# A change to a kernel

A Trainium2 kernel in raw Bass. Each change is traced through the code before it is run; then its result is given, and at the end why.

## The inputs

From the reference program:

~~~python
D_MODEL = 1024
BATCH = 1
SEQ = 1024
DEPTH = 1
DEC_BATCH = 8
DEC_SEQ = 1
PAST_LEN = 8192
PAGE_SIZE = 128
NSA_HEADS = 8
NSA_KV_HEADS = 2
NSA_HPG = NSA_HEADS // NSA_KV_HEADS
HEAD_DIM = 64
NSA_WIDTH = NSA_HEADS * HEAD_DIM
CMP_BLOCK = 32
CMP_STRIDE = 16
CMP_HID = 256
SEL_BLOCK = 64
SEL_TOPN = 16
WINDOW = 512
Q_BLOCK = 64
MLSTM_HEADS = 4
MLSTM_DK = 128
MLSTM_DV = 128
MLSTM_WIDTH = MLSTM_HEADS * MLSTM_DV
MLSTM_CHUNK = 64
FFN_HIDDEN = ((8 * D_MODEL + 3 * 256 - 1) // (3 * 256)) * 256
REL_BUCKETS = 32
REL_MAX_DIST = 1024
N_KV_GROUPS = 6
OFF_QA = 0
OFF_KVA = OFF_QA + NSA_WIDTH
OFF_GA = OFF_KVA + N_KV_GROUPS * NSA_KV_HEADS * HEAD_DIM
OFF_QB = OFF_GA + 3 * NSA_HEADS
OFF_KB = OFF_QB + MLSTM_HEADS * MLSTM_DK
OFF_VB = OFF_KB + MLSTM_HEADS * MLSTM_DK
OFF_IFB = OFF_VB + MLSTM_WIDTH
OFF_OB = OFF_IFB + 2 * MLSTM_HEADS
OFF_MG = OFF_OB + MLSTM_WIDTH
N_IN = OFF_MG + 2 * D_MODEL
NEG = -1e30
BIG = 1e9
EPS = 1e-6
~~~

The reference program's inputs, by name, type and shape:

~~~text
x_prompt: float32 [1, 1024, 1024]
x_sample: float32 [8, 1, 1024]
c_prompt: float32 [1, 1024]
c_sample: float32 [8, 1024]
cache_nsa_kv: float32 [1, 640, 128, 4, 2, 64]
cache_nsa_win: float32 [1, 8, 512, 2, 2, 64]
state_mlstm_C: float32 [1, 8, 4, 128, 128]
state_mlstm_n: float32 [1, 8, 4, 128]
state_mlstm_m: float32 [1, 8, 4]
page_table: int32 [8, 64]
rel_bias: float32 [32, 8]
w_ada: float32 [1, 1024, 6144]
b_ada: float32 [1, 6144]
norm_mix_g: float32 [1, 1024]
norm_ffn_g: float32 [1, 1024]
w_in: float32 [1, 1024, 5408]
mlstm_gate_b: float32 [1, 8]
cmp_pe: float32 [1, 2, 32, 64]
cmp_w1: float32 [1, 2, 32, 64, 256]
cmp_w2: float32 [1, 2, 256, 64]
mlstm_norm_g: float32 [1, 512]
w_branch_a: float32 [1, 512, 1024]
w_branch_b: float32 [1, 512, 1024]
w_out: float32 [1, 1024, 1024]
w_ffn_in: float32 [1, 1024, 5632]
w_ffn_out: float32 [1, 2816, 1024]
w_ada_final: float32 [1024, 2048]
b_ada_final: float32 [2048]
norm_final_g: float32 [1024]
~~~

## The kernel

This version passes the check below. Parts that the changes do not touch are left out, as marked.

~~~python
from contextlib import ExitStack
import numpy as np
import concourse.bass as bass
from concourse import mybir
F32 = mybir.dt.float32
F32R = mybir.dt.float32r
I32 = mybir.dt.int32
U32 = mybir.dt.uint32
ALU = mybir.AluOpType
ACT = mybir.ActivationFunctionType
AX = mybir.AxisListType
P = 128
D = 1024
T = 1024
B = 8
# ... lines 16 to 18 left out
GT = TT // 3
NG = 3
H = 8
G = 2
HD = 64
PAST = 8192
# ... lines 25 to 27 left out
STRIDE = 16
NPIECE = PAST // STRIDE
# ... lines 30 to 35 left out
MH = 4
MD = 128
FF = 2816
NBUCKET = 32
# ... lines 40 to 47 left out
NEG = -1e30
FLOOR = -1e20
EPS = 1e-6
BUCKET_START = [*range(16), 16, 21, 27, 35, 46, 59, 77, 99, 128, 166, 216, 280, 363, 470, 609, 790]
NREV = 8320
NFWD = 1152
# ... lines 54 to 56 left out
class Chain:
    def __init__(self, eng, sem, base=0):
        self.eng, self.sem, self.base, self.n, self.per = eng, sem, base, 0, None
    def start(self, i, per):
        self.i, self.per, self.n = i, per, 0
    def step(self, ins):
        ins.then_inc(self.sem, 1)
        self.n += 1
    def link(self, ins):
        self.step(ins)
        if self.per is None:
            self.eng.wait_ge(self.sem, self.base + self.n)
        else:
            self.eng.wait_ge(self.sem, self.i * self.per + self.base + self.n)
    def done(self):
        assert self.per == self.n, (self.per, self.n)
class Core:
    def __init__(self, nc, ins, outs):
        self.nc, self.i, self.o = nc, ins, outs
        self.ctx = ExitStack()
        self.stage_sems = []
    def sem(self, name, start=0):
        s = self.nc.alloc_semaphore(name=name)
        if start:
            self.nc.gpsimd.sem_inc(s, start)
        self.stage_sems.append(s)
        return s
# ... lines 84 to 89 left out
    def sb(self, name, shape, dt=F32, ctx=None):
        return (ctx or self.ctx).enter_context(self.nc.sbuf_tensor(name, shape, dt))
    def ps(self, name, shape):
        return self.ctx.enter_context(self.nc.psum_tensor(name, shape, F32))
    def dram(self, name, shape, dt=F32):
        return self.nc.dram_tensor(name, shape, dt).ap()
def shared_buffers(k):
    k.bank = [k.ps(f"bank{n}", [P, 512]) for n in range(8)]
    k.ident = k.sb("ident", [P, P])
    k.ones = k.sb("ones", [P, P])
    k.vecT = k.sb("vecT", [P, NVEC])
    k.modT = k.sb("modT", [P, 64, 9])
    k.modA = k.sb("modA", [P, 3, DK, 9])
    k.bias_cmp = k.sb("bias_cmp", [64, 512])
    k.bias_win = k.sb("bias_win", [64, 512])
# ... lines 105 to 107 left out
    k.biasfwd_d = k.dram("biasfwd_d", (H, NFWD))
    k.biasrev_d = k.dram("biasrev_d", (B * H, NREV))
# ... lines 110 to 116 left out
def cache_compress(k):
# ... lines 118 to 120 left out
    HP = NPIECE // 2
# ... lines 122 to 136 left out
    s_wa, s_ad, s_ads, s_adT, s_mod, s_modA = (k.sem(f"s_c_{x}") for x in ("wa", "ad", "ads", "adT", "mod", "modA"))
# ... lines 138 to 141 left out
        crow, adas = scratch[0:9, :], scratch[:, 0:512]
# ... lines 143 to 154 left out
        hs = k.sb("chs", [P, 2, G, NPIECE], ctx=ctx)
# ... lines 156 to 244 left out
            def modulation(m):
                pe.wait_ge(s_wa, 16 * (m + 1))
                for half in range(2):
                    for q in range(4):
                        mm = pe.matmul(k.bank[7][32 * q:32 * q + 32, :], cT[:, 4 * half + q, :], wada[:, 4 * half + q, :],
                                       start=(half == 0), stop=(half == 1))
                mm.then_inc(s_ad, 1)
# ... lines 252 to 541 left out
def norm(k, tag, src, n, dst, keep=None, load=None, rest=None):
    nc = k.nc
    shift = (0, 24, 48)[n]
    s_sq, s_sum, s_ms, s_rt, s_rstd = (k.sem(f"{x}_{tag}") for x in ("s_sq", "s_sum", "s_ms", "s_rt", "s_rstd"))
# ... lines 546 to 548 left out
    with ExitStack() as ctx:
        sq = k.sb(f"sq_{tag}", [P, 4, GT], ctx=ctx)
# ... lines 551 to 568 left out
        def squares(eng, g, odd, sem):
            if load is not None:
                eng.wait_ge(s_load[g], 16)
            for c in range(odd, DK, 2):
                f = g * DK + c
                x = src[:, c, GT * g:GT * g + GT]
                if f >= 4:
                    eng.wait_ge(s_sum, f - 3)
                ins = eng.tensor_tensor(sq[:, f % 4, :], x, x, ALU.mult) if odd else eng.activation(sq[:, f % 4, :], x, ACT.Square)
                ins.then_inc(sem, 1)
        @block.scalar
        def _(act):
# ... lines 581 to 583 left out
            def scale(g):
                w = GT if g < NG - 1 else T - GT * (NG - 1)
                for c in range(DK):
                    f = g * DK + c
                    act.wait_ge(s_mul, f + 1)
                    act.activation(dst[:, c, GT * g:GT * g + w], tmp[:, f % 4, 0:w], ACT.Identity, scale=k.modA[:, n, c, 0:1],
                                   bias=k.modT[:, shift + c, 0:1]).then_inc(s_out, 1)
            def scale_round(g):
                w = GT if g < NG - 1 else T - GT * (NG - 1)
                for c in range(DK + 1):
                    f = g * DK + c
                    if c < DK:
                        act.wait_ge(s_mul, f + 1)
                        act.activation(tmp[:, f % 4, 0:w], tmp[:, f % 4, 0:w], ACT.Identity, scale=k.modA[:, n, c, 0:1],
                                       bias=k.modT[:, shift + c, 0:1]).then_inc(s_out, 1)
# ... lines 599 to 603 left out
            if rest is not None:
                scale = scale_round
# ... lines 606 to 675 left out
def mlstm_project(k):
# ... lines 677 to 679 left out
    s_w, s_gb = [k.sem(f"s_mw{j}") for j in range(2)], k.sem("s_gb")
# ... lines 681 to 683 left out
    with ExitStack() as ctx:
# ... lines 685 to 719 left out
        def _(pe):
# ... lines 721 to 732 left out
            def turn(r):
# ... lines 734 to 741 left out
                else:
                    mm = pe.transpose(b[0:m, 0:32], smT[:, tokens(ti)], k.ident[0:32, 0:32])
# ... lines 744 to 757 left out
            pe.matmul(k.bank[0][:, 0:8], k.ones[0:1, :], gb[0:1, :], start=True, stop=True).then_inc(s_gbb, 1)
        @block.scalar
        def _(act):
            def round_w(u):
                act.wait_ge(s_w[u % 2], 16 * (u // 2 + 1) + (16 if u == 12 else 0))
# ... lines 763 to 765 left out
                act.activation(wH[:, u % 2, :, 0:n], w[:, u % 2, :, 0:n], ACT.Copy).then_inc(s_wh, 1)
            round_w(0)
            round_w(1)
            for u in range(NU):
                for g in range(NG):
                    t = slice(GT * g, GT * g + GT)
                    dst = (k.qbT[:, u % 4, t], k.kbT[:, u % 4, t], vT[:, u % 4, t], smT[:, t])[u // 4]
                    act.wait_ge(s_fill, NG * u + g + 1)
                    act.activation(dst, k.bank[(NG * u + g) % 4][0:width(u), 0:GT], ACT.Copy,
                                   scale=float(MD) ** -0.5 if u // 4 == 1 else 1.0).then_inc(s_ev, 1)
# ... lines 776 to 778 left out
        def _(dve):
            def rest_w(u):
                n = width(u)
                dve.wait_ge(s_wh, u + 1)
                dve.tensor_tensor(wL[:, u % 2, :, 0:n], w[:, u % 2, :, 0:n], wH[:, u % 2, :, 0:n], ALU.subtract).then_inc(s_wl, 1)
            def keep(r):
# ... lines 785 to 787 left out
                if kind == 0:
                    dst = k.kb[:, ti, :] if ti < NTI else k.kb_s[:, :]
                elif kind == 1:
                    dst = k.vb[:, ti, :, 0:MD] if ti < NTI else k.vb_s[:, :, 0:MD]
# ... lines 792 to 796 left out
            dve.memset(k.vb[:, :, :, MD:MD + 1], 1.0).then_inc(s_one, 1)
            dve.memset(k.vb_s[:, :, MD:MD + 1], 1.0).then_inc(s_one, 1)
# ... lines 799 to 801 left out
                    for r in range(3):
                        keep(r)
            rest_w(12)
            for r in range(3, 27):
                keep(r)
            dve.wait_ge(s_gbb, 1)
            dve.tensor_copy(gbb[:, :], k.bank[0][:, 0:8]).then_inc(s_gbs, 1)
            dve.wait_ge(s_gbs, 1)
            dve.wait_ge(s_trs, 27)
            dve.tensor_tensor(k.small[:, :, 24:32], k.small[:, :, 24:32], gbb[:, :].unsqueeze(1).to_broadcast([P, NTI, 8]), ALU.add).then_inc(s_add, 1)
# ... lines 812 to 822 stand in the diff
    NC = T // P
    W = MD + 1
    wada_v = k.i["w_ada"][0].rearrange("(k p) n -> p k n", p=P)
    wfin_v = k.i["w_ada_final"].rearrange("(k p) n -> p k n", p=P)
    with ExitStack() as ctx:
        adas = k.sb("madas", [P, 512], ctx=ctx)
        wada = k.sb("mwada", [P, 2, DK, 512], ctx=ctx)
        tab = k.sb("tab", [64, NBUCKET], ctx=ctx)
        rev = k.sb("rev", [64, NREV], ctx=ctx)
        fwd = k.sb("fwd", [H, NFWD], ctx=ctx)
        tri = k.sb("tri", [P, P], ctx=ctx)
        low = k.sb("low", [P, P], ctx=ctx)
        g1 = k.sb("mg1", [P, NC, MH], ctx=ctx)
        g2 = k.sb("mg2", [P, NC, MH], ctx=ctx)
        lf = k.sb("lf", [P, NC, MH], ctx=ctx)
        bc = k.sb("bcum", [P, NC, MH], ctx=ctx)
# ... lines 839 to 868 stand in the diff
            pool.affine_select(out=tri[:, :], in_=tri[:, :], compare_op=ALU.is_ge, fill=0.0, base=0,
# ... lines 870 to 889 stand in the diff
            dve.tensor_scalar(g2[:, :, :], f, 0.0, None, ALU.min).then_inc(s_lf, 1)
            dve.wait_ge(s_e, 2)
            dve.wait_ge(s_lf, 1)
            dve.tensor_tensor(lf[:, :, :], g2[:, :, :], g1[:, :, :], ALU.subtract).then_inc(s_lf, 1)
            dve.wait_ge(s_bc, 1)
# ... lines 895 to 1007 stand in the diff
            pe.wait_ge(s_tri, 4)
            pe.matmul(k.bank[0][:, 0:NC * MH], tri[:, :], lf[:, :, :].rearrange("p c h -> p (c h)"), start=True, stop=True)
            pe.matmul(k.bank[1][:, 0:NC * MH], k.ones[:, :], lf[:, :, :].rearrange("p c h -> p (c h)"), start=True, stop=True).then_inc(s_bc, 1)
            pe.wait_ge(s_lf, 4)
            def modulation(m):
                pe.wait_ge(s_wa[m % 2], 16 * (m // 2 + 1))
                if m:
                    pe.wait_ge(s_mod, m)
                for half in range(2):
                    for q in range(4):
                        mm = pe.matmul(k.bank[7][32 * q:32 * q + 32, :], k.cT[:, 4 * half + q, :], wada[:, m % 2, 4 * half + q, :],
                                       start=(half == 0), stop=(half == 1))
                mm.then_inc(s_ad, 1)
            def modulation_turn(m):
                pe.wait_ge(s_ads, m + 1)
# ... lines 1023 to 1062 stand in the diff
        @block.sync
        def _(sp):
            for m in range(NC):
                if m >= 2:
# ... lines 1067 to 1087 stand in the diff
def mlstm_decode(k):
    nc = k.nc
    W = MD + 1
    BH = B * MH
    s_in, s_chain, s_e, s_bcp, s_bcs, s_km, s_U, s_C = (k.sem(f"s_d_{x}") for x in ("in", "chain", "e", "bcp", "bcs", "km", "U", "C"))
    s_nT, s_h, s_sum, s_rt, s_st, s_nrow = (k.sem(f"s_d_{x}") for x in ("nT", "h", "sum", "rt", "st", "nrow"))
    with ExitStack() as ctx:
        C = k.sb("Cs", [P, BH, W], ctx=ctx)
        n0 = k.sb("n0", [BH, P], ctx=ctx)
        nrow = k.sb("nrow", [BH, P], ctx=ctx)
# ... lines 1098 to 1102 left out
        ein = k.sb("dein", [B, 3, MH], ctx=ctx)
# ... lines 1104 to 1108 left out
        hT = k.sb("dhT", [P, MH, B], ctx=ctx)
# ... lines 1110 to 1113 left out
        i_, f = k.small_s[:, 24:28], k.small_s[:, 28:32]
        @block.sync
        def _(sp):
            sp.dma_start(m0[:, :], k.i["state_mlstm_m"][0]).then_inc(s_in, 16)
            sp.dma_start(n0[:, :], k.i["state_mlstm_n"][0].rearrange("b h d -> (b h) d")).then_inc(s_in, 16)
            sp.dma_start(C[:, :, 0:MD], k.i["state_mlstm_C"][0].rearrange("b h d e -> d (b h) e")).then_inc(s_in, 16)
            sp.wait_ge(s_C, 2 + len(groups))
            sp.dma_start(k.o["C_sample"][0].rearrange("b h d e -> d (b h) e"), C[:, :, 0:MD]).then_inc(s_st, 16)
            sp.wait_ge(s_chain, 4)
            sp.dma_start(k.o["m_sample"][0], mm_[:, :]).then_inc(s_st, 16)
            sp.wait_ge(s_nrow, 1)
            sp.dma_start(k.o["n_sample"][0].rearrange("b h d -> (b h) d"), nrow[:, :]).then_inc(s_st, 16)
            sp.wait_ge(s_st, 48)
        @block.vector
        def _(dve):
            ch = Chain(dve, s_chain)
            ch.link(dve.scalar_tensor_tensor(out=g1[:, :], in0=f, scalar=-1.0, in1=f, op0=ALU.mult, op1=ALU.max))
            dve.wait_ge(s_e, 2)
            dve.wait_ge(s_in, 48)
            ch.link(dve.scalar_tensor_tensor(out=g2[:, :], in0=f, scalar=0.0, in1=g1[:, :], op0=ALU.min, op1=ALU.subtract))
            ch.link(dve.tensor_tensor(g2[:, :], g2[:, :], m0[:, :], ALU.add))
            ch.link(dve.tensor_tensor(mm_[:, :], g2[:, :], i_, ALU.max))
            ch.link(dve.tensor_tensor(ein[:, 0], g2[:, :], mm_[:, :], ALU.subtract))
            ch.link(dve.tensor_scalar(ein[:, 1], mm_[:, :], -1.0, None, ALU.mult))
            ch.link(dve.tensor_tensor(ein[:, 2], i_, mm_[:, :], ALU.subtract))
            dve.wait_ge(s_e, 3)
            ch.link(dve.tensor_tensor(dg[:, :, :, :], k.ident[0:B, 0:B].unsqueeze(1).unsqueeze(3).to_broadcast([B, 2, B, MH]),
                                      ein[:, 0:2].unsqueeze(2).to_broadcast([B, 2, B, MH]), ALU.mult))
            ch.link(dve.tensor_tensor(kws[:, :].rearrange("b (h d) -> b h d", h=MH), k.kb_s[:, :].rearrange("b (h d) -> b h d", h=MH),
                                      ein[:, 2].unsqueeze(2).to_broadcast([B, MH, MD]), ALU.mult))
            for b in range(B):
                dve.tensor_scalar(km[:, b, :], kws[:, :], k.ident[0:B, b:b + 1], None, ALU.mult).then_inc(s_km, 1)
# ... lines 1146 to 1148 left out
            dve.tensor_copy(C[:, :, MD:W], k.bank[6][:, 0:BH].unsqueeze(2)).then_inc(s_C, 1)
            dve.wait_ge(s_bcs, 1)
            dve.wait_ge(s_C, 1)
            dve.tensor_tensor(C[:, :, :], C[:, :, :], wb[:, 0].unsqueeze(2).to_broadcast([P, BH, W]), ALU.mult).then_inc(s_C, 1)
            dve.wait_ge(s_C, 2)
            for n, (a, w) in enumerate(groups):
                dve.wait_ge(s_U, n + 1)
                dve.tensor_tensor(C[:, a:a + w, :], C[:, a:a + w, :],
                                  k.bank[n % 6][:, 0:w * W].rearrange("p (n e) -> p n e", n=w), ALU.add).then_inc(s_C, 1)
            dve.wait_ge(s_C, 2 + len(groups))
# ... lines 1159 to 1161 left out
            den = k.bank[1][:, 0:BH].rearrange("p (h b) -> p h b", h=MH)
# ... lines 1163 to 1173 left out
            dve.wait_ge(s_rt, 1)
# ... lines 1175 to 1180 left out
        def _(act):
            act.wait_ge(s_chain, 1)
            act.activation(g1[:, :], g1[:, :], ACT.Exp, scale=-1.0).then_inc(s_e, 1)
# ... lines 1184 to 1216 left out
def nsa_project(k):
# ... lines 1218 to 1220 left out
    s_w, s_wh, s_wl = [k.sem(f"s_n_w{j}") for j in range(2)], k.sem("s_n_wh"), k.sem("s_n_wl")
    s_fill, s_ev, s_tr, s_trs, s_out = (k.sem(f"s_n_{x}") for x in ("fill", "ev", "tr", "trs", "out"))
    s_gate, s_qs, s_u = k.sem("s_n_gate"), k.sem("s_n_qs"), [k.sem(f"s_n_u{g}") for g in range(NG)]
    with ExitStack() as ctx:
# ... lines 1225 to 1294 left out
        def _(act):
# ... lines 1296 to 1303 left out
            for u in range(NU):
                for g in range(NG):
                    t = slice(GT * g, GT * g + GT)
                    act.wait_ge(s_fill, NG * u + g + 1)
                    act.activation(k.qT[:, u, t] if u < 4 else kvT[:, u - 4, t], k.bank[(NG * u + g) % 4][:, 0:GT], ACT.Copy,
                                   scale=float(HD) ** -0.5 if u < 4 else 1.0).then_inc(s_ev, 1)
# ... lines 1310 to 1327 left out
def prompt_compress(k):
# ... lines 1329 to 1334 left out
    s_q0, s_qp, s_pt, s_gt, s_st, s_sig = (k.sem(f"s_ds_{x}") for x in ("q0", "qp", "pt", "gt", "st", "sig"))
    s_const, s_sc, s_ch, s_nm, s_exp, s_p, s_imp = (k.sem(f"s_ds_{x}") for x in ("const", "sc", "ch", "nm", "exp", "p", "imp"))
# ... lines 1337 to 1346 left out
        mx = k.sb("dsmx", [64, 1], ctx=ctx)
# ... lines 1348 to 1361 left out
        S = k.sb("dsS", [64, NPIECE], ctx=ctx)
# ... lines 1363 to 1523 left out
def prompt_attention(k):
# ... lines 1525 to 1531 left out
    SW = T + 5 * P + 64
    SLOTS = 3
# ... lines 1534 to 1557 left out
        last = (ns + nw) // P
# ... lines 1559 to 1580 left out
        S = k.sb("Sp", [P, SLOTS, G, SW], ctx=ctx)
        PT = k.sb("PTp", [P, 2, 14, G, P], ctx=ctx)
        mxp = k.sb("mxp", [P, 2, G, 3, 2], ctx=ctx)
        mx = k.sb("mxr", [P, 2, G, 3], ctx=ctx)
# ... lines 1585 to 1643 left out
            def scores(u, c):
                ti, j = units[u]
                n = first_chunk[u] + c
                if u == 0:
                    pe.wait_ge(s_mz, 1)
                if n >= 2:
                    pe.wait_ge(s_add, chunk_adds[n - 1])
                for kind, lo, w, at in chunks(ti)[c]:
                    for g in range(G):
                        half = slice(HD * g, HD * g + HD)
                        src = {"sel": k.ksT, "cmp": k.kcpT}.get(kind, k.kwT)
                        a = lo + (P * max(ti - 4, 0) if kind in ("far", "win") else 0)
                        mm = pe.matmul(k.bank[2 * (n % 2) + g][:, at:at + w], k.qT[half, j, P * ti:P * ti + P], src[half, a:a + w],
                                       start=True, stop=True)
                mm.then_inc(s_sc, 1)
# ... lines 1659 to 1677 left out
            def products(u):
                ti, j = units[u]
                ns, nw, nn = keys(ti)
                pe.wait_ge(s_pta, by_act(first_fill[u + 1]))
                pe.wait_ge(s_ptd, by_dve(first_fill[u + 1]))
                if u:
                    pe.wait_ge(s_om, u)
                n = (ns + nw) // P + 1
                for t in range(n):
                    br, first, last = (1, 0, ti) if t <= ti else (2, ti + 1, n - 2) if t < n - 1 else (0, t, t)
                    for g in range(G):
                        d = slice(HD * g, HD * g + HD)
                        if t <= ti:
                            v, w = k.kv[:, t, 384 + HD * g:384 + HD * g + HD], P
                        elif t < n - 1:
                            v, w = k.kv[:, max(ti - 4, 0) + t - (ti + 1), 640 + HD * g:640 + HD * g + HD], P
                        else:
                            v, w = k.vcp[0:nn, d], nn
                        mm = pe.matmul(k.bank[7][d, P * br:P * br + P], v, PT[0:w, u % 2, t, g, :], start=(t == first), stop=(t == last))
                mm.then_inc(s_pv, 1)
# ... lines 1698 to 1762 left out
            def bounds(u):
                dve.wait_ge(s_add, adds[u + 1])
                dve.tensor_reduce(mx[:, u % 2], mxp[:, u % 2, :, :, 0:2 if units[u][0] >= 4 else 1], AX.X, ALU.max).then_inc(s_nmr, 1)
                dve.wait_ge(s_nmr, u + 1)
                if u >= 2:
                    dve.wait_ge(s_exp, u - 1)
                dve.tensor_scalar(nm[:, u % 2], mx[:, u % 2], FLOOR, -1.0, ALU.max, ALU.mult).then_inc(s_nm, 1)
# ... lines 1770 to 1776 left out
            def output(u):
                dve.wait_ge(s_pv, u + 1)
                dve.wait_ge(s_pta, by_act(first_fill[u + 1]))
                dve.wait_ge(s_ptd, by_dve(first_fill[u + 1]))
                if u >= 2:
                    dve.wait_ge(s_o, u - 1)
                dve.tensor_tensor(ob[:, u % 2], k.bank[7][:, 0:3 * P].rearrange("p (b q) -> p b q", b=3), rT[:, u % 2], ALU.mult).then_inc(s_om, 1)
# ... lines 1784 to 1831 left out
def decode_attention(k):
    nc = k.nc
    BG = B * G
    NSELK = TOPN * SEL
    NEAR = PAST // SEL - 13
    s_bias, s_far, s_pc = (k.sem(f"s_da_{x}") for x in ("bias", "far", "pc"))
    s_q0, s_qp, s_vc, s_z, s_const, s_ch = (k.sem(f"s_da_{x}") for x in ("q0", "qp", "vc", "z", "const", "ch"))
# ... lines 1839 to 1848 left out
        S = k.sb("dS", [64, 1024 + NSELK], ctx=ctx)
# ... lines 1850 to 1852 left out
        mx = k.sb("dmx", [64, 4], ctx=ctx)
# ... lines 1854 to 2052 left out
    cs = c if isinstance(c, slice) else bass.ds(c, 1)
# ... lines 2054 to 2063 left out
        mm = pe.matmul(out, a[x], b[y], start=start and n == 0, stop=stop and n == 2)
# ... lines 2065 to 2294 left out
    s_hm = k.sem("s_f_hm", start=2)
# ... lines 2296 to 2306 left out
        hm = k.sb("fhm", [P, 2, GT], ctx=ctx)
# ... lines 2308 to 2455 left out
            k.hbT = k.sb("hbT", [P, MH, TT], ctx=actx)
# ... lines 2457 to 2460 left out
                k.qbT = k.sb("qbT", [P, MH, TT], ctx=ctx)
                k.kbT = k.sb("kbT", [P, MH, TT], ctx=ctx)
                k.kb = k.sb("kb", [P, NTI, 512], ctx=ctx)
                k.kb_s = k.sb("kb_s", [B, 512], ctx=ctx)
                k.vb = k.sb("vb", [P, NTI, MH, MD + 1], ctx=ctx)
# ... lines 2466 to 2540 left out
def kernel(**inputs):
# ... lines 2542 to 2546 left out
    arrays, ins, outs = {}, {}, {}
# ... lines 2548 to 2550 left out
        ins[name] = nc.dram_tensor(f"in_{name}", a.shape, _mybir.dt.from_np(a.dtype), kind="ExternalInput").ap()
    for name, shape in _OUTS:
        outs[name] = nc.dram_tensor(f"out_{name}", shape, F32, kind="ExternalOutput").ap()
# ... lines 2554 to 2556 left out
~~~

## The check

Each version is built for the chip and then run in the instruction-level simulator with its race detector on. The run must end, and the outputs must be finite and agree with the reference within bounds. A version can fail by a data race, a semaphore race, a deadlock, NaN or inf, wrong values, a read of memory that it has not written, or a refusal by the build. The simulator fills memory that was never written with NaN and refuses most reads of bytes that still belong to an earlier tile. The race detector takes semaphore waits and drains, with what follows from them, as order. Queue order serves between TensorE's matmuls and transposes, except in the row-tile case below; on another engine it does not order a compute instruction's write after an earlier compute instruction's read, whatever the distance. It also counts as data races, when nothing orders them, two engines on one PSUM bank and 32-partition quadrant, reads included; two matmuls from different row tiles of one tiling mode into one bank and quadrant; and two Pool instructions in which different Q7 cores both read or both write the same 16 partitions, the cores being counted from each operand's start partition. A wait on an engine's compute instruction covers its earlier compute instructions. Most reads of SBUF or PSUM bytes last written under another tensor's name are refused, padding included.

## Change 1, to the kernel above

~~~diff
--- before.py
+++ after.py
@@ -812,11 +812,13 @@
             dve.tensor_tensor(k.small_s[:, 24:32], k.small_s[:, 24:32], gbb[0:B, :], ALU.add).then_inc(s_add, 1)
 def mlstm_scan(k):
     nc = k.nc
-    s_tri, s_chain, s_lf, s_bc, s_e = k.sem("s_tri"), k.sem("s_mchain"), k.sem("s_lf"), k.sem("s_bc"), k.sem("s_me")
-    s_diag, s_crow, s_cmrow, s_q, s_S, s_B, s_A, s_swT = (k.sem(f"s_m_{x}") for x in ("diag", "crow", "cm", "q", "S", "B", "A", "swT"))
-    s_E, s_w, s_swTs, s_kw, s_QC = (k.sem(f"s_m_{x}") for x in ("E", "w", "swTs", "kw", "QC"))
-    s_U, s_sw, s_C = (k.sem(f"s_m_{x}", start=1) for x in ("U", "sw", "C"))
-    s_hn, s_hT, s_hTs, s_st, s_init, s_hsq, s_hrt = (k.sem(f"s_m_{x}") for x in ("hn", "hT", "hTs", "st", "init", "hsq", "hrt"))
+    s_tri, s_ch, s_lf, s_bc, s_e, s_cs, s_init = (k.sem(f"s_m_{x}") for x in ("tri", "ch", "lf", "bc", "e", "cs", "init"))
+    s_diag, s_crow, s_cm, s_ein, s_w, s_E, s_S, s_sw, s_swT, s_swTs = (
+        k.sem(f"s_m_{x}") for x in ("diag", "crow", "cm", "ein", "w", "E", "S", "sw", "swT", "swTs"))
+    s_A, s_na, s_kw, s_B, s_num, s_Csc, s_U, s_C, s_den, s_hb = (
+        k.sem(f"s_m_{x}") for x in ("A", "na", "kw", "B", "num", "Csc", "U", "C", "den", "hb"))
+    s_mu, s_hs, s_sq, s_var, s_rt, s_hm, s_hmp, s_hT, s_hTs, s_hTa, s_st = (
+        k.sem(f"s_m_{x}") for x in ("mu", "hs", "sq", "var", "rt", "hm", "hmp", "hT", "hTs", "hTa", "st"))
     s_ad, s_ads, s_adT, s_mod, s_modA = (k.sem(f"s_m_{x}") for x in ("ad", "ads", "adT", "mod", "modA"))
     s_wa = [k.sem(f"s_m_wa{j}") for j in range(2)]
     s_tab, s_rev, s_neg, s_fwd, s_bst = (k.sem(f"s_m_{x}") for x in ("tab", "rev", "neg", "fwd", "bst"))
@@ -839,30 +841,68 @@
         bl = k.sb("blast", [P, NC, MH], ctx=ctx)
         cs = k.sb("cs", [P, NC, MH], ctx=ctx)
         diag = k.sb("mdiag", [P, MH, P], ctx=ctx)
-        cm = k.sb("cm", [P, MH, P], ctx=ctx)
-        ee = k.sb("ee", [P, MH, P], ctx=ctx)
-        sw = k.sb("sw", [P, MH, P], ctx=ctx)
+        X = k.sb("mX", [P, 2, MH, P], ctx=ctx)
+        sq = k.sb("msq", [P, MH, P], ctx=ctx)
         swT = k.sb("swT", [P, MH, P], ctx=ctx)
-        kw = k.sb("kw", [P, MH, P], ctx=ctx)
-        qc = k.sb("qc", [P, MH, P], ctx=ctx)
+        kw = k.sb("kw", [P, 2, MH, P], ctx=ctx)
         rmax = k.sb("rmax", [P, MH], ctx=ctx)
         cmax = k.sb("cmax", [P, MH], ctx=ctx)
         mx = k.sb("mx", [P, MH], ctx=ctx)
-        nmx = k.sb("nmx", [P, MH], ctx=ctx)
+        nmx = k.sb("nmx", [P, 2, MH], ctx=ctx)
         ml = k.sb("ml", [P, MH], ctx=ctx)
         mst = k.sb("mst", [P, MH], ctx=ctx)
-        ein = k.sb("ein", [P, 4, MH], ctx=ctx)
-        wx = k.sb("wx", [P, 4, MH], ctx=ctx)
+        ein = k.sb("ein", [P, 2, 4, MH], ctx=ctx)
+        wx = k.sb("wx", [P, 2, 4, MH], ctx=ctx)
         C = k.sb("Cst", [P, MH, W], ctx=ctx)
-        num = k.sb("num", [P, MH, W], ctx=ctx)
-        den = k.sb("den", [P, MH], ctx=ctx)
+        num = k.sb("num", [P, 2, MH, W], ctx=ctx)
+        den = k.sb("den", [P, 2, MH], ctx=ctx)
         hb = k.sb("hbuf", [P, NC * MH, P], ctx=ctx)
         mu = k.sb("mu", [P, NC * MH], ctx=ctx)
         var = k.sb("var", [P, NC * MH], ctx=ctx)
-        PER = 16
         block = ctx.enter_context(nc.Block())
+        def heads(c):
+            return slice(MH * c, MH * c + MH)
+        def halves(a):
+            return k.bank[a][:, 0:2 * W].rearrange("p (h e) -> p h e", h=2)
         @block.gpsimd
         def _(pool):
+            def diagonal(i):
+                if i:
+                    pool.wait_ge(s_crow, i)
+                pool.tensor_tensor(diag[:, :, :], k.ident[:, :].unsqueeze(1).to_broadcast([P, MH, P]),
+                                   cs[:, i].unsqueeze(2).to_broadcast([P, MH, P]), ALU.mult).then_inc(s_diag, 1)
+            def weighted_keys(i):
+                pool.wait_ge(s_w, i + 1)
+                if i >= 2:
+                    pool.wait_ge(s_U, i - 1)
+                pool.tensor_tensor(kw[:, i % 2], k.kb[:, i].rearrange("p (h d) -> p h d", h=MH),
+                                   wx[:, i % 2, 2].unsqueeze(2).to_broadcast([P, MH, P]), ALU.mult).then_inc(s_kw, 1)
+            def scaled_state(i):
+                pool.wait_ge(s_B, i + 1)
+                pool.tensor_tensor(C[:, :, :], C[:, :, :], wx[:, i % 2, 3].unsqueeze(2).to_broadcast([P, MH, W]), ALU.mult).then_inc(s_Csc, 1)
+            def output(i):
+                pool.wait_ge(s_den, i + 1)
+                pool.tensor_tensor(hb[:, heads(i), :], num[:, i % 2, :, 0:MD], den[:, i % 2].unsqueeze(2).to_broadcast([P, MH, MD]),
+                                   ALU.mult).then_inc(s_hb, 1)
+            def centred(i):
+                pool.wait_ge(s_mu, i + 1)
+                pool.tensor_tensor(hb[:, heads(i), :], hb[:, heads(i), :], mu[:, heads(i)].unsqueeze(2).to_broadcast([P, MH, MD]),
+                                   ALU.subtract).then_inc(s_hs, 1)
+            ends = BUCKET_START[1:] + [PAST + 1]
+            buckets = list(enumerate(zip(BUCKET_START, ends)))
+            def biases(part):
+                if part == 0:
+                    pool.memset(rev[:, PAST + 1:NREV], NEG).then_inc(s_neg, 1)
+                    pool.wait_ge(s_tab, 16 * B)
+                if part < 3:
+                    for n, (lo, hi) in (buckets[0:20], buckets[20:31], buckets[31:32])[part]:
+                        pool.tensor_copy(rev[:, PAST - hi + 1:PAST - lo + 1], tab[:, n:n + 1].to_broadcast([64, hi - lo])).then_inc(s_rev, 1)
+                if part == 3:
+                    pool.wait_ge(s_rev, NBUCKET)
+                    pool.wait_ge(s_neg, 1)
+                    pool.tensor_copy(fwd[:, :], rev[0:H, PAST + 127:PAST + 127 - NFWD:-1]).then_inc(s_fwd, 1)
+                    pool.tensor_copy(k.bias_cmp[:, :], rev[:, 31:31 + 512 * STRIDE:STRIDE]).then_inc(s_fwd, 1)
+                    pool.tensor_copy(k.bias_win[:, :], rev[:, PAST - 511:PAST + 1]).then_inc(s_fwd, 1)
             pool.memset(tri[:, :], 1.0).then_inc(s_tri, 1)
             pool.memset(low[:, :], 0.0).then_inc(s_tri, 1)
             pool.wait_ge(s_tri, 2)
@@ -870,20 +910,91 @@
                                pattern=[[1, P]], channel_multiplier=-1).then_inc(s_tri, 1)
             pool.affine_select(out=low[:, :], in_=low[:, :], compare_op=ALU.is_ge, fill=NEG, base=0,
                                pattern=[[-1, P]], channel_multiplier=1).then_inc(s_tri, 1)
-            ends = BUCKET_START[1:] + [PAST + 1]
-            pool.memset(rev[:, PAST + 1:NREV], NEG).then_inc(s_neg, 1)
-            pool.wait_ge(s_tab, 16 * B)
-            for n, (lo, hi) in enumerate(zip(BUCKET_START, ends)):
-                pool.tensor_copy(rev[:, PAST - hi + 1:PAST - lo + 1], tab[:, n:n + 1].to_broadcast([64, hi - lo])).then_inc(s_rev, 1)
-            pool.wait_ge(s_rev, NBUCKET)
-            pool.wait_ge(s_neg, 1)
-            pool.tensor_copy(fwd[:, :], rev[0:H, PAST + 127:PAST + 127 - NFWD:-1]).then_inc(s_fwd, 1)
-            pool.tensor_copy(k.bias_cmp[:, :], rev[:, 31:31 + 512 * STRIDE:STRIDE]).then_inc(s_fwd, 1)
-            pool.tensor_copy(k.bias_win[:, :], rev[:, PAST - 511:PAST + 1]).then_inc(s_fwd, 1)
+            pool.wait_ge(s_cs, 1)
+            diagonal(0)
+            diagonal(1)
+            weighted_keys(0)
+            for i in range(NC):
+                scaled_state(i)
+                if i + 2 < NC:
+                    diagonal(i + 2)
+                if i:
+                    centred(i - 1)
+                if i + 1 < NC:
+                    weighted_keys(i + 1)
+                output(i)
+                if i < 4:
+                    biases(i)
+            centred(NC - 1)
+            pool.wait_ge(s_rt, 2)
+            for c in range(1, NC, 2):
+                pool.tensor_tensor(hb[:, heads(c), :], hb[:, heads(c), :], var[:, heads(c)].unsqueeze(2).to_broadcast([P, MH, MD]),
+                                   ALU.mult).then_inc(s_hmp, 1)
         @block.vector
         def _(dve):
-            ch = Chain(dve, s_chain)
+            ch = Chain(dve, s_ch)
             f, i_ = k.small[:, :, 28:32], k.small[:, :, 24:28]
+            crow = k.bank[0][:, :].rearrange("p (h s) -> p h s", h=MH)
+            def front(i):
+                dve.wait_ge(s_crow, i + 1)
+                if i >= 2:
+                    dve.wait_ge(s_swT, i - 1)
+                ch.step(dve.tensor_reduce(cmax[:, :], crow, AX.X, ALU.max))
+                dve.tensor_tensor(X[:, i % 2], crow, low[:, :].unsqueeze(1).to_broadcast([P, MH, P]), ALU.add).then_inc(s_cm, 1)
+                dve.wait_ge(s_cm, i + 1)
+                ch.link(dve.tensor_reduce(rmax[:, :], X[:, i % 2], AX.X, ALU.max))
+            def bounds(i):
+                csi, bci = cs[:, i], bc[:, i]
+                ch.step(dve.tensor_tensor(mx[:, :], rmax[:, :], mst[:, :], ALU.max))
+                ch.link(dve.tensor_tensor(ml[:, :], cmax[:, :], mst[:, :], ALU.max))
+                if i >= 2:
+                    dve.wait_ge(s_E, i - 1)
+                    dve.wait_ge(s_w, i - 1)
+                ch.step(dve.tensor_scalar(nmx[:, i % 2], mx[:, :], -1.0, None, ALU.mult))
+                ch.step(dve.tensor_tensor(ein[:, i % 2, 0], mst[:, :], mx[:, :], ALU.subtract))
+                ch.step(dve.tensor_tensor(ein[:, i % 2, 2], csi, ml[:, :], ALU.subtract))
+                ch.link(dve.tensor_tensor(ein[:, i % 2, 3], mst[:, :], ml[:, :], ALU.subtract))
+                ch.link(dve.tensor_tensor(mst[:, :], bl[:, i], ml[:, :], ALU.add))
+                dve.tensor_tensor(ein[:, i % 2, 1], nmx[:, i % 2], bci, ALU.subtract).then_inc(s_ein, 1)
+            def scores(i):
+                dve.wait_ge(s_E, i + 1)
+                dve.wait_ge(s_S, i + 1)
+                dve.tensor_tensor(X[:, i % 2], k.bank[1][:, :].rearrange("p (h s) -> p h s", h=MH), X[:, i % 2], ALU.mult).then_inc(s_sw, 1)
+            def carried(i):
+                dve.wait_ge(s_w, i + 1)
+                dve.wait_ge(s_B, i + 1)
+                if i >= 2:
+                    dve.wait_ge(s_hb, i - 1)
+                for a in range(2):
+                    dve.tensor_tensor(num[:, i % 2, 2 * a:2 * a + 2, :], halves(5 + a),
+                                      wx[:, i % 2, 0, 2 * a:2 * a + 2].unsqueeze(2).to_broadcast([P, 2, W]), ALU.mult).then_inc(s_num, 1)
+            def state(i):
+                dve.wait_ge(s_Csc, i + 1)
+                dve.wait_ge(s_U, i + 1)
+                for a in range(2):
+                    dve.tensor_tensor(C[:, 2 * a:2 * a + 2, :], C[:, 2 * a:2 * a + 2, :], halves(5 + a), ALU.add).then_inc(s_C, 1)
+            def divided(i):
+                dve.wait_ge(s_num, 2 * i + 2)
+                dve.wait_ge(s_A, i + 1)
+                for a in range(2):
+                    n = num[:, i % 2, 2 * a:2 * a + 2, :]
+                    dve.tensor_tensor(n, n, halves(3 + a), ALU.add).then_inc(s_na, 1)
+                dve.wait_ge(s_na, 2 * i + 2)
+                z, d = num[:, i % 2, :, MD:W], den[:, i % 2]
+                ch.link(dve.scalar_tensor_tensor(out=d.unsqueeze(2), in0=z, scalar=-1.0, in1=z, op0=ALU.mult, op1=ALU.max))
+                ch.link(dve.tensor_tensor(d, d, wx[:, i % 2, 1], ALU.max))
+                dve.reciprocal(d, d).then_inc(s_den, 1)
+            def modulation(m):
+                dve.wait_ge(s_adT, m + 1)
+                dve.tensor_tensor(k.modT[:, 4 * m + 32:4 * m + 36, :], k.bank[7][:, 0:36].rearrange("p (c r) -> p c r", r=9),
+                                  k.vecT[:, 4 * m + 32:4 * m + 36].unsqueeze(2).to_broadcast([P, 4, 9]), ALU.add).then_inc(s_mod, 1)
+            def means(i):
+                dve.wait_ge(s_hb, i + 1)
+                ch.link(dve.tensor_reduce(mu[:, heads(i)], hb[:, heads(i), :], AX.X, ALU.add))
+                dve.tensor_scalar(mu[:, heads(i)], mu[:, heads(i)], 1.0 / MD, None, ALU.mult).then_inc(s_mu, 1)
+            def variances(i):
+                dve.wait_ge(s_sq, i + 1)
+                dve.tensor_reduce(var[:, heads(i)], sq[:, :, :], AX.X, ALU.add).then_inc(s_var, 1)
             dve.memset(mst[:, :], 0.0).then_inc(s_init, 1)
             dve.memset(C[:, :, :], 0.0).then_inc(s_init, 1)
             ch.link(dve.scalar_tensor_tensor(out=g1[:, :, :], in0=f, scalar=-1.0, in1=f, op0=ALU.mult, op1=ALU.max))
@@ -895,113 +1006,89 @@
             dve.tensor_copy(bc[:, :, :], k.bank[0][:, 0:NC * MH].rearrange("p (c h) -> p c h", h=MH)).then_inc(s_lf, 1)
             dve.tensor_copy(bl[:, :, :], k.bank[1][:, 0:NC * MH].rearrange("p (c h) -> p c h", h=MH)).then_inc(s_lf, 1)
             dve.wait_ge(s_lf, 4)
-            ch.link(dve.tensor_tensor(cs[:, :, :], i_, bc[:, :, :], ALU.subtract))
+            dve.tensor_tensor(cs[:, :, :], i_, bc[:, :, :], ALU.subtract).then_inc(s_cs, 1)
+            dve.wait_ge(s_cs, 1)
             dve.wait_ge(s_init, 2)
             dve.wait_ge(s_tri, 4)
-            base = ch.n
-            with dve.Fori(0, NC) as i:
-                ch.base = base
-                ch.start(i, PER)
-                csi = cs[:, bass.ds(i, 1), :].rearrange("p o h -> p (o h)")
-                bci = bc[:, bass.ds(i, 1), :].rearrange("p o h -> p (o h)")
-                dve.tensor_tensor(diag[:, :, :], k.ident[:, :].unsqueeze(1).to_broadcast([P, MH, P]),
-                                  csi.unsqueeze(2).to_broadcast([P, MH, P]), ALU.mult).then_inc(s_diag, 1)
-                crow = k.bank[0][:, :].rearrange("p (h s) -> p h s", h=MH)
-                dve.wait_ge(s_crow, i + 1)
-                dve.tensor_reduce(cmax[:, :], crow, AX.X, ALU.max).then_inc(s_cmrow, 1)
-                ch.link(dve.tensor_tensor(cm[:, :, :], crow, low[:, :].unsqueeze(1).to_broadcast([P, MH, P]), ALU.add))
-                ch.link(dve.tensor_reduce(rmax[:, :], cm[:, :, :], AX.X, ALU.max))
-                dve.wait_ge(s_cmrow, i * 2 + 1)
-                ch.link(dve.tensor_tensor(mx[:, :], rmax[:, :], mst[:, :], ALU.max))
-                ch.link(dve.tensor_tensor(ml[:, :], cmax[:, :], mst[:, :], ALU.max))
-                ch.link(dve.tensor_scalar(nmx[:, :], mx[:, :], -1.0, None, ALU.mult))
-                ch.link(dve.tensor_tensor(ein[:, 0], mst[:, :], mx[:, :], ALU.subtract))
-                ch.link(dve.tensor_tensor(ein[:, 1], nmx[:, :], bci, ALU.subtract))
-                ch.link(dve.tensor_tensor(ein[:, 2], csi, ml[:, :], ALU.subtract))
-                ch.link(dve.tensor_tensor(ein[:, 3], mst[:, :], ml[:, :], ALU.subtract))
-                dve.tensor_tensor(mst[:, :], bl[:, bass.ds(i, 1), :].rearrange("p o h -> p (o h)"), ml[:, :], ALU.add).then_inc(s_cmrow, 1)
-                dve.wait_ge(s_w, i + 1)
-                dve.tensor_tensor(kw[:, :, :], k.kb[:, bass.ds(i, 1), :].rearrange("p o (h d) -> p (o h) d", h=MH),
-                                  wx[:, 2].unsqueeze(2).to_broadcast([P, MH, P]), ALU.mult).then_inc(s_kw, 1)
-                dve.wait_ge(s_E, i * 4 + 4)
-                dve.wait_ge(s_S, i + 1)
-                dve.tensor_tensor(sw[:, :, :], k.bank[1][:, :].rearrange("p (h s) -> p h s", h=MH), ee[:, :, :], ALU.mult).then_inc(s_sw, 1)
-                dve.wait_ge(s_B, i + 1)
-                for a in range(2):
-                    last = dve.tensor_tensor(num[:, 2 * a:2 * a + 2, :], k.bank[5 + a][:, 0:2 * W].rearrange("p (h e) -> p h e", h=2),
-                                             wx[:, 0, 2 * a:2 * a + 2].unsqueeze(2).to_broadcast([P, 2, W]), ALU.mult)
-                    last.then_inc(s_QC, 1)
-                ch.link(dve.tensor_tensor(C[:, :, :], C[:, :, :], wx[:, 3].unsqueeze(2).to_broadcast([P, MH, W]), ALU.mult))
-                dve.wait_ge(s_QC, i * 2 + 2)
-                dve.wait_ge(s_A, i + 1)
-                for a in range(2):
-                    ch.link(dve.tensor_tensor(num[:, 2 * a:2 * a + 2, :], num[:, 2 * a:2 * a + 2, :],
-                                              k.bank[3 + a][:, 0:2 * W].rearrange("p (h e) -> p h e", h=2), ALU.add))
-                dve.wait_ge(s_U, i + 2)
-                for a in range(2):
-                    dve.tensor_tensor(C[:, 2 * a:2 * a + 2, :], C[:, 2 * a:2 * a + 2, :],
-                                      k.bank[5 + a][:, 0:2 * W].rearrange("p (h e) -> p h e", h=2), ALU.add).then_inc(s_C, 1)
-                ch.link(dve.scalar_tensor_tensor(out=den[:, :].unsqueeze(2), in0=num[:, :, MD:W], scalar=-1.0, in1=num[:, :, MD:W],
-                                                 op0=ALU.mult, op1=ALU.max))
-                ch.link(dve.tensor_tensor(den[:, :], den[:, :], wx[:, 1], ALU.max))
-                ch.link(dve.reciprocal(den[:, :], den[:, :]))
-                ch.link(dve.tensor_tensor(hb[:, bass.ds(i * MH, MH), :], num[:, :, 0:MD],
-                                          den[:, :].unsqueeze(2).to_broadcast([P, MH, MD]), ALU.mult))
-                ch.done()
-                dve.wait_ge(s_adT, i + 1)
-                dve.tensor_tensor(k.modT[:, bass.ds(i * 4 + 32, 4), :], k.bank[7][:, 0:36].rearrange("p (c r) -> p c r", r=9),
-                                  k.vecT[:, bass.ds(i * 4 + 32, 4)].unsqueeze(2).to_broadcast([P, 4, 9]), ALU.add).then_inc(s_mod, 1)
+            front(0)
+            bounds(0)
+            for i in range(NC):
+                scores(i)
+                carried(i)
+                if i:
+                    modulation(i - 1)
+                    means(i - 1)
+                if i + 1 < NC:
+                    front(i + 1)
+                state(i)
+                if i + 1 < NC:
+                    bounds(i + 1)
+                divided(i)
+                if i >= 2:
+                    variances(i - 2)
+            modulation(NC - 1)
+            means(NC - 1)
+            variances(NC - 2)
             dve.wait_ge(s_mod, NC)
             for n, lo, g in ((1, 32, 72), (2, 56, 80)):
                 dve.scalar_tensor_tensor(out=k.modA[:, n], in0=k.modT[:, lo:lo + 8, :], scalar=1.0,
                                          in1=k.vecT[:, g:g + 8].unsqueeze(2).to_broadcast([P, 8, 9]),
                                          op0=ALU.add, op1=ALU.mult).then_inc(s_modA, 1)
-            ch.per, ch.base = None, base + NC * PER
-            ch.n = 0
-            n = NC * MH
-            ch.link(dve.tensor_reduce(mu[:, :], hb[:, :, :], AX.X, ALU.add))
-            ch.link(dve.tensor_scalar(mu[:, :], mu[:, :], 1.0 / MD, None, ALU.mult))
-            for c in range(NC):
-                s = slice(MH * c, MH * c + MH)
-                dve.tensor_tensor(hb[:, s, :], hb[:, s, :], mu[:, s].unsqueeze(2).to_broadcast([P, MH, MD]), ALU.subtract).then_inc(s_hn, 1)
-            for c in range(NC):
-                dve.wait_ge(s_hsq, c + 1)
-                dve.tensor_reduce(var[:, MH * c:MH * c + MH], (ee if c % 2 else cm)[:, :, :], AX.X, ALU.add).then_inc(s_hn, 1)
-            dve.wait_ge(s_hn, 2 * NC)
-            ch.link(dve.tensor_scalar(var[:, :], var[:, :], 1.0 / MD, EPS, ALU.mult, ALU.add))
-            dve.wait_ge(s_hrt, 1)
-            ch.link(dve.reciprocal(var[:, :], var[:, :]))
-            for c in range(NC):
-                s = slice(MH * c, MH * c + MH)
-                dve.tensor_tensor(hb[:, s, :], hb[:, s, :], var[:, s].unsqueeze(2).to_broadcast([P, MH, MD]), ALU.mult).then_inc(s_hn, 1)
-            for c in range(NC):
+            variances(NC - 1)
+            dve.wait_ge(s_var, NC)
+            dve.tensor_scalar(var[:, :], var[:, :], 1.0 / MD, EPS, ALU.mult, ALU.add).then_inc(s_var, 1)
+            dve.wait_ge(s_rt, 1)
+            dve.reciprocal(var[:, :], var[:, :]).then_inc(s_rt, 1)
+            dve.wait_ge(s_rt, 2)
+            dve.wait_ge(s_hs, NC)
+            for c in range(0, NC, 2):
+                dve.tensor_tensor(hb[:, heads(c), :], hb[:, heads(c), :], var[:, heads(c)].unsqueeze(2).to_broadcast([P, MH, MD]),
+                                  ALU.mult).then_inc(s_hm, 1)
+            for c in range(0, NC, 2):
                 dve.wait_ge(s_hT, c + 1)
                 dve.tensor_tensor(k.hbT[:, :, P * c:P * c + P], k.bank[c % 4][:, :].rearrange("p (h t) -> p h t", h=MH),
                                   k.vecT[:, 88:92].unsqueeze(2).to_broadcast([P, MH, P]), ALU.mult).then_inc(s_hTs, 1)
         @block.scalar
         def _(act):
-            act.wait_ge(s_chain, 1)
+            def weights(i):
+                act.wait_ge(s_ein, i + 1)
+                if i >= 2:
+                    act.wait_ge(s_kw, i - 1)
+                    act.wait_ge(s_Csc, i - 1)
+                    act.wait_ge(s_den, i - 1)
+                act.activation(wx[:, i % 2], ein[:, i % 2], ACT.Exp).then_inc(s_w, 1)
+                for h in range(MH):
+                    ins = act.activation(X[:, i % 2, h, :], X[:, i % 2, h, :], ACT.Exp, bias=nmx[:, i % 2, h:h + 1])
+                ins.then_inc(s_E, 1)
+            def squares(i):
+                act.wait_ge(s_hs, i + 1)
+                if i:
+                    act.wait_ge(s_var, i)
+                act.activation(sq[:, :, :], hb[:, heads(i), :], ACT.Square).then_inc(s_sq, 1)
+            act.wait_ge(s_ch, 1)
             act.activation(g1[:, :, :], g1[:, :, :], ACT.Exp, scale=-1.0).then_inc(s_e, 1)
             act.wait_ge(s_e, 1)
             act.activation(g1[:, :, :], g1[:, :, :], ACT.Ln, bias=1.0).then_inc(s_e, 1)
-            with act.Fori(0, NC) as i:
-                act.wait_ge(s_U, i + 1)
-                act.activation(qc[:, :, :], k.qbT[:, :, bass.ds(i * P, P)], ACT.Copy).then_inc(s_q, 1)
-                act.wait_ge(s_cmrow, i * 2 + 2)
-                act.activation(wx[:, :, :], ein[:, :, :], ACT.Exp).then_inc(s_w, 1)
-                for h in range(MH):
-                    act.activation(ee[:, h, :], cm[:, h, :], ACT.Exp, bias=nmx[:, h:h + 1]).then_inc(s_E, 1)
+            weights(0)
+            for i in range(NC):
+                act.wait_ge(s_swT, i + 1)
+                if i:
+                    act.wait_ge(s_A, i)
+                act.activation(swT[:, :, :], k.bank[2][:, :].rearrange("p (h s) -> p h s", h=MH), ACT.Copy).then_inc(s_swTs, 1)
                 act.wait_ge(s_ad, i + 1)
                 act.activation(adas[:, :], k.bank[7][:, :], ACT.Copy).then_inc(s_ads, 1)
-                act.wait_ge(s_swT, i + 1)
-                act.activation(swT[:, :, :], k.bank[2][:, :].rearrange("p (h s) -> p h s", h=MH), ACT.Copy).then_inc(s_swTs, 1)
-            for c in range(NC):
-                act.wait_ge(s_hn, c + 1)
-                if c >= 2:
-                    act.wait_ge(s_hn, NC + c - 1)
-                act.activation((ee if c % 2 else cm)[:, :, :], hb[:, MH * c:MH * c + MH, :], ACT.Square).then_inc(s_hsq, 1)
-            act.wait_ge(s_chain, 2 + NC * PER + 3)
-            act.activation(var[:, :], var[:, :], ACT.Sqrt).then_inc(s_hrt, 1)
+                if i + 1 < NC:
+                    weights(i + 1)
+                if i:
+                    squares(i - 1)
+            squares(NC - 1)
+            act.wait_ge(s_var, NC + 1)
+            act.activation(var[:, :], var[:, :], ACT.Sqrt).then_inc(s_rt, 1)
+            for c in range(1, NC, 2):
+                act.wait_ge(s_hT, c + 1)
+                for h in range(MH):
+                    ins = act.activation(k.hbT[:, h, P * c:P * c + P], k.bank[c % 4][:, P * h:P * h + P], ACT.Copy, scale=k.vecT[:, 88 + h:89 + h])
+                ins.then_inc(s_hTa, 1)
         @block.tensor
         def _(pe):
             pe.wait_ge(s_lf, 2)
@@ -1023,40 +1110,59 @@
                 for q in range(4):
                     mm = pe.matmul(k.bank[7][:, 9 * q:9 * q + 9], adas[:, P * q:P * q + P], k.sel[:, :], start=True, stop=True)
                 mm.then_inc(s_adT, 1)
+            def row(i):
+                pe.wait_ge(s_diag, i + 1)
+                if i:
+                    pe.wait_ge(s_cm, i)
+                pe.matmul(k.bank[0][:, :], k.ones[:, :], diag[:, :, :].rearrange("p h s -> p (h s)"), start=True, stop=True).then_inc(s_crow, 1)
+            def products(i):
+                if i:
+                    pe.wait_ge(s_sw, i)
+                for h in range(MH):
+                    mm = pe.matmul(k.bank[1][:, P * h:P * h + P], k.qbT[:, h, P * i:P * i + P], k.kbT[:, h, P * i:P * i + P], start=True, stop=True)
+                mm.then_inc(s_S, 1)
+            row(0)
+            products(0)
+            row(1)
+            pe.wait_ge(s_init, 2)
             for i in range(NC):
-                pe.wait_ge(s_diag, i + 1)
-                pe.matmul(k.bank[0][:, :], k.ones[:, :], diag[:, :, :].rearrange("p h s -> p (h s)"), start=True, stop=True).then_inc(s_crow, 1)
-                pe.wait_ge(s_q, i + 1)
+                if i:
+                    pe.wait_ge(s_C, 2 * i)
+                for h in range(MH):
+                    mm = pe.matmul(k.bank[5 + h // 2][:, W * (h % 2):W * (h % 2) + W], k.qbT[:, h, P * i:P * i + P], C[:, h, :], start=True, stop=True)
+                mm.then_inc(s_B, 1)
                 pe.wait_ge(s_sw, i + 1)
+                if i:
+                    pe.wait_ge(s_swTs, i)
                 for h in range(MH):
-                    mm = pe.matmul(k.bank[1][:, P * h:P * h + P], qc[:, h, :], k.kbT[:, h:h + 1, bass.ds(i * P, P)].rearrange("p o t -> p (o t)"),
-                                   start=True, stop=True)
-                mm.then_inc(s_S, 1)
+                    mm = pe.transpose(k.bank[2][:, P * h:P * h + P], X[:, i % 2, h, :], k.ident[:, :])
+                mm.then_inc(s_swT, 1)
+                pe.wait_ge(s_kw, i + 1)
+                pe.wait_ge(s_num, 2 * i + 2)
+                for h in range(MH):
+                    mm = pe.matmul(k.bank[5 + h // 2][:, W * (h % 2):W * (h % 2) + W], kw[:, i % 2, h, :], k.vb[:, i, h, :], start=True, stop=True)
+                mm.then_inc(s_U, 1)
                 modulation(i)
-                pe.wait_ge(s_C, i * 2 + 1)
+                pe.wait_ge(s_swTs, i + 1)
+                if i:
+                    pe.wait_ge(s_na, 2 * i)
                 for h in range(MH):
-                    mm = pe.matmul(k.bank[5 + h // 2][:, W * (h % 2):W * (h % 2) + W], qc[:, h, :], C[:, h, :], start=True, stop=True)
-                mm.then_inc(s_B, 1)
-                pe.wait_ge(s_sw, i + 2)
-                for h in range(MH):
-                    mm = pe.transpose(k.bank[2][:, P * h:P * h + P], sw[:, h, :], k.ident[:, :])
-                mm.then_inc(s_swT, 1)
+                    mm = pe.matmul(k.bank[3 + h // 2][:, W * (h % 2):W * (h % 2) + W], swT[:, h, :], k.vb[:, i, h, :], start=True, stop=True)
+                mm.then_inc(s_A, 1)
+                if i + 1 < NC:
+                    products(i + 1)
+                if i + 2 < NC:
+                    row(i + 2)
                 modulation_turn(i)
-                pe.wait_ge(s_swTs, i + 1)
-                v = k.vb[:, bass.ds(i, 1), :, :]
-                for h in range(MH):
-                    mm = pe.matmul(k.bank[3 + h // 2][:, W * (h % 2):W * (h % 2) + W], swT[:, h, :], v[:, :, h, :].rearrange("p o e -> p (o e)"),
-                                   start=True, stop=True)
-                mm.then_inc(s_A, 1)
-                pe.wait_ge(s_QC, i * 2 + 2)
-                for h in range(MH):
-                    mm = pe.matmul(k.bank[5 + h // 2][:, W * (h % 2):W * (h % 2) + W], kw[:, h, :], v[:, :, h, :].rearrange("p o e -> p (o e)"),
-                                   start=True, stop=True)
-                mm.then_inc(s_U, 1)
             for c in range(NC):
-                pe.wait_ge(s_hn, 2 * NC + c + 1)
-                if c >= 4:
-                    pe.wait_ge(s_hTs, c - 3)
+                if c % 2 == 0:
+                    pe.wait_ge(s_hm, c // 2 + 1)
+                    if c >= 4:
+                        pe.wait_ge(s_hTs, (c - 4) // 2 + 1)
+                else:
+                    pe.wait_ge(s_hmp, c // 2 + 1)
+                    if c >= 4:
+                        pe.wait_ge(s_hTa, (c - 4) // 2 + 1)
                 for h in range(MH):
                     mm = pe.transpose(k.bank[c % 4][:, P * h:P * h + P], hb[:, MH * c + h, :], k.ident[:, :])
                 mm.then_inc(s_hT, 1)
@@ -1067,21 +1173,20 @@
                     sp.wait_ge(s_ad, m - 1)
                 src = wada_v[:, :, 512 * (8 + m):512 * (9 + m)] if m < 4 else wfin_v[:, :, 512 * (m - 4):512 * (m - 3)]
                 sp.dma_start(wada[:, m % 2], src).then_inc(s_wa[m % 2], 16)
-                if m == 1:
+                if m == 0:
                     with nc.allow_non_contiguous_dma(reason="a 32 x 8 table, transposed"):
                         for b in range(B):
                             sp.dma_start(tab[8 * b:8 * b + 8, :], k.i["rel_bias"].rearrange("n h -> h n")).then_inc(s_tab, 16)
-                if m == 3:
-                    sp.wait_ge(s_rev, NBUCKET)
-                    sp.wait_ge(s_neg, 1)
-                    sp.dma_start(k.biasrev_d, rev[:, :]).then_inc(s_bst, 16)
-                    sp.wait_ge(s_fwd, 3)
-                    sp.dma_start(k.biasfwd_d, fwd[:, :]).then_inc(s_bst, 16)
-            sp.wait_ge(s_C, 2 * NC + 1)
+            sp.wait_ge(s_rev, NBUCKET)
+            sp.wait_ge(s_neg, 1)
+            sp.dma_start(k.biasrev_d, rev[:, :]).then_inc(s_bst, 16)
+            sp.wait_ge(s_fwd, 3)
+            sp.dma_start(k.biasfwd_d, fwd[:, :]).then_inc(s_bst, 16)
+            sp.wait_ge(s_C, 2 * NC)
             sp.dma_start(k.o["C_prompt"][0, 0].rearrange("h d e -> d h e"), C[:, :, 0:MD]).then_inc(s_st, 16)
             with nc.allow_non_contiguous_dma(reason="512 normalizer entries"):
                 sp.dma_start(k.o["n_prompt"][0, 0].rearrange("h d -> d h"), C[:, :, MD:W].rearrange("p h o -> p (h o)")).then_inc(s_st, 16)
-            sp.wait_ge(s_cmrow, 2 * NC)
+            sp.wait_ge(s_ein, NC)
             sp.dma_start(k.o["m_prompt"][0], mst[0:1, :]).then_inc(s_st, 16)
             sp.wait_ge(s_st, 48)
             sp.wait_ge(s_bst, 32)
~~~

### Trace

1. Hunks in order.
 - Semaphores: new set; the `start=1` group is gone.
 - Buffers: `cm`, `ee`, `sw`, `qc` become `X[2]` and `sq`. `kw`, `nmx`, `ein`, `wx`, `num`, `den` get two slots.
 - Pool: `diagonal`, `weighted_keys`, `scaled_state`, `output`, `centred`, biases in four parts, odd final multiplies.
 - Vector: unrolled `front`, `bounds`, `scores`, `carried`, `state`, `divided`, `means`, `variances`.
 - Scalar: `weights`, `swT` copy, `adas` copy, `squares`, odd `hbT` chunks.
 - Tensor: `row` (bank 0), `products` (bank 1), transposes (bank 2), A (3, 4), B and U (5, 6), modulation (7).
 - Sync: `tab` loads at m=0, bias stores after the loop, new counts.

2. Banks 0 and 1. Can `row(0)` overwrite `bc`'s source? The PE waits `s_lf, 4`, after both copies. `row(1)` waits `s_diag` 2 and `s_cm` 1. The `cmax` reduce has no `s_cm` increment, but it precedes the X add on Vector, so the wait covers it. `row(7)` needs `s_cm` 7, from `front(6)`. `diagonal(i)` waits `s_crow, i` before rewriting `diag`. `products(i)` waits `s_sw, i`, the read of bank 1 by `scores(i-1)`. Both banks are ordered.

3. X. `front(2)` writes slot 0 after `s_swT` 1, transpose 0. `front(7)` waits 6, transpose 5, same slot. Scalar exponentiates in place after `s_ein`, whose increment follows the linked `rmax` reduce. `scores` waits `s_E, i + 1`, carried by the fourth head's activation, which covers the first three. Transposes wait `s_sw`. This closes.

4. `bounds`. Are the `step` calls without waits enough? `mx` is a step, and the `ml` link waits for the full count before `nmx` and `ein 0` read it. `nmx` is read by `ein 1` after two further links. `mst` is overwritten after the `ein 3` link, which covers both of its reads by `ein`. At i=2, `s_E` 1 and `s_w` 1 free slot 0; `s_w` 1 follows `s_ein` 1, so Vector's own read of `nmx` is covered. The next `rmax` and `cmax` writes follow links after their readers. The Chain count is only ever raised by Vector, in order.

5. `wx`. `scaled_state(i)` reads `wx[..., 3]` and waits only on `s_B`. Is the exponential ordered? `weighted_keys(i)` ran earlier on Pool and waited `s_w, i + 1`: before the loop for 0, in trip i-1 otherwise. On reuse, `weights(2)` waits `s_kw` 1, `s_Csc` 1, `s_den` 1. The last covers `carried(0)` and the `max` that reads slot 1 of `wx`. Closed.

6. C and banks 5, 6. Trip 0: PE waits `s_init` 2, B reads C, Pool scales after `s_B` 1. Vector waits `s_num` in `divided`, while U waits `s_num` 2 after both `carried` reads. `state(0)` waits `s_Csc` 1 and `s_U` 1, and raises `s_C` to 2. B(1) waits 2. In trip 7, B waits 14 and the final C is at 16, which is `2 * NC` for the DMA. Pool's rewrite at i=1 follows `s_B` 2, hence `s_C` 2. Ordered.

7. `num`, `den`, banks 3, 4. `carried(2)` waits `s_hb` 1 before reusing slot 0. `divided` waits `s_num` 2i+2 and `s_na` 2i+2, with links before the reciprocal. A(i) waits `s_na, 2 * i`; the Scalar copy into `swT` waits `s_A, i`, and transposes wait `s_swTs, i`. Closed by those waits.

8. `hb`, `mu`, `sq`, `var`. `means(i)` waits `s_hb`; `centred(i)` waits `s_mu`, after both Vector accesses. `squares(i)` waits `s_hs, i + 1` and `s_var, i`. `variances` are called for 0 to 5, then 6, then 7. `s_var` 9 follows the scaling; `s_rt` 1 is Scalar's and 2 is Vector's, issued after waiting for 1, so no rival increment exists. The multiplies split even and odd chunks and wait for `s_rt` 2.

9. Can the engines wait in a ring? Trip 0: Pool's `weighted_keys(1)` needs `weights(1)`, which needs `bounds(1)` after `state(0)`. `state(0)` needs Pool's earlier scaling and U(0). `front(1)` needs `row(1)`, issued before the PE loop. Trip 3: `row(5)` needs `diagonal(5)` (Pool trip 3, after `row(4)`) and `front(4)` (Vector trip 3). PE `modulation(3)` needs Vector `modulation(2)`, which follows `carried(3)` and needs `turn(2)`, all ahead. Vector's `means(2)` needs `output(2)`, which needs A(2) and `weights(3)`, both in trip 2. Trip 7: no row, products or weights are asked for. Scalar's `squares(6)` needs `s_var` 6 from `variances(5)`, reached after `divided(7)`, whose copy of `swT` Scalar already issued. No ring.

10. Bank 7. `adas` copy i follows `s_ad` i+1, which on the PE comes after turn i-1; turn waits `s_ads`, and the next modulation waits `s_mod`. Closed.

11. Biases. The slices hold 20, 11 and 1 buckets, 32 in all; part 3 waits `s_rev` 32 and `s_neg` 1. The eight `tab` loads are awaited at the full 128. Sync no longer stalls the `wada` stream on Pool.

12. Final transposes. Chunk 4 reuses bank 0 after `s_hTs` 1 (chunk 0), 6 after 2; chunk 5 reuses bank 1 after `s_hTa` 1, 7 after 2. Chunk 3 reuses bank 3 after `s_hm` 2, which covers Vector's last read. Even and odd chunks write disjoint columns of `hbT`. The Scalar copy takes a `[P, 1]` scale; the Trainium skill allows per-partition pointer scales. Whether the builder treats Copy differently is not printed.

13. Space. The five removed 2048-byte buffers equal the added 10,240 bytes of X, `sq` and doubled `kw`. Net growth is `num` 2064 + `den` 16 + `nmx` 16 + `ein` 64 + `wx` 64 = 2224 bytes. With TT = 1032 taken from T + B, the stage takes about 112,170 bytes, the projections, `hbT` and small rows about 87,570, and the printed shared buffers, with a `vecT` of about 92 columns, about 8,660: near 208,400 of about 212,800. Several shared lines are left out, so the total cannot be completed; `cT` and `sel` are about 1,060 bytes by their indices. No printed line shows an overflow.

14. Values. The exponents, masks, maxima and the order of state use match the earlier formulas; direct `qbT` slices replace `qc` exactly.

15. The riskiest new access is Pool's in-place scaling of C between B's read and Vector's addition, closed by `pool.wait_ge(s_B, i + 1)` and `dve.wait_ge(s_Csc, i + 1)`. No fault was found; the remaining doubts are space and the pointer scale on Copy. The forecast is a pass.

Verdict before the run: it passes the check (chance of passing: 86 in 100).

### Result

The version passed the check. It also gave the right result on a Trainium2 chip.

## Why change 1 passed

A near version deadlocked:

~~~text
DeadlockException: Deadlock detected!
simulate(): machine quiescent with 47 timeline(s) still parked — deadlock:
  core 0 I-18126: parked on SemWait { wait: SyncWait { sync_type: semaphore, id: 128, ant_name: Some("s_m_mu"), wait_mode: sem_ge_imm, wait_value: Some(1), wait_reg: None }, receive_overhead_ns: 35 }
  core 0 I-18321: parked on SemWait { wait: SyncWait { sync_type: semaphore, id: 118, ant_name: Some("s_m_A"), wait_mode: sem_ge_imm, wait_value: Some(2), wait_reg: None }, receive_overhead_ns: 7 }
[cut]
~~~

From that version to this one:

~~~diff
--- before.py
+++ after.py
@@ -1016,4 +1016,7 @@
                 scores(i)
                 carried(i)
+                if i:
+                    modulation(i - 1)
+                    means(i - 1)
                 if i + 1 < NC:
                     front(i + 1)
@@ -1022,7 +1025,4 @@
                     bounds(i + 1)
                 divided(i)
-                if i:
-                    modulation(i - 1)
-                    means(i - 1)
                 if i >= 2:
                     variances(i - 2)
~~~

The fragile spot is where Vector issues `modulation(i - 1)`. On the Tensor queue `modulation(i)` stands ahead of the matmuls that raise `s_A` for trip i, and for m > 0 it runs `pe.wait_ge(s_mod, m)`. Vector's `modulation(i - 1)` must therefore precede `divided(i)`, which runs `dve.wait_ge(s_A, i + 1)`. Here the calls under `if i:` come straight after `carried(i)`, so they do.

In the near version they follow `divided(i)`. In trip 1 Vector waits in `divided(1)` for `s_A` 2, and Tensor waits for `s_mod` 1 before it can issue those matmuls. `s_mod` 1 comes only from Vector's `modulation(0)`, queued behind `divided(1)`.

The message shows `s_m_A` waiting for 2, likely Vector's side, and `s_m_mu` waiting for 1, likely Pool in `centred(0)`, starved because `means(0)` moved too. Pool is a victim: trip 1's weighted keys were already issued in Pool trip 0. The `s_mod` entry is not among the printed lines and is inferred. The old loop also ran modulation after the division, but for the same trip, so `s_mod` i came from the trip before.

The deciding rule comes from the code: a blocked wait holds everything later in that queue.

The trace in hindsight. The forecast was right. Step 9 decided it: it places Vector's `modulation(2)` after `carried(3)` and "all ahead" of Tensor's `modulation(3)`. It did not spell out that the `s_A` matmuls queue behind that modulation, the edge that closes the near version's ring. Step 15 named the in-place scaling of C as riskiest, another place than the near version's fault.

Step 5 is false in "reads slot 1 of `wx`": at `weights(2)` the buffer slot is 0, and 1 is the component index in `wx[:, i % 2, 1]`.

Step 13 rested on left-out lines (`TT`, `NVEC`, `small`, `cT`, `sel`), and step 12 left Copy with a pointer scale open. The passing build and the right chip result settle both doubts.

To carry over. When per-trip work is delayed by one trip in a software-pipelined loop, follow each semaphore that another engine awaits early in its trip, and check that its producer is issued before the first wait in that queue which depends on that engine's later work.
